# A change to a kernel

A Trainium2 kernel in raw Bass. Each change is traced through the code before it is run; then its result is given, and at the end why.

## The inputs

From the reference program:

~~~python
D_MODEL = 1024
BATCH = 1
SEQ = 128
DEPTH = 1
DEC_BATCH = 1
DEC_SEQ = 256
PAST_LEN = 128
GRID_W = 64
M_HEADS = 16
M_HEAD_DIM = 64
M_INNER = M_HEADS * M_HEAD_DIM
M_GROUPS = 2
M_STATE = 128
M_CONV = 5
M_CHUNK = 128
M_XBC = M_INNER + 2 * M_GROUPS * M_STATE
M_COLS = M_INNER + M_XBC + 2 * M_HEADS
R_HEADS = 16
R_HEAD_DIM = 64
R_INNER = R_HEADS * R_HEAD_DIM
R_DECAY_RANK = 64
R_ICLR_RANK = 64
R_GATE_RANK = 128
R_COLS = 3 * R_INNER + 2 * R_DECAY_RANK + 2 * R_ICLR_RANK + R_GATE_RANK
R_SPLITS = (R_INNER, 2 * R_INNER, 3 * R_INNER, 3 * R_INNER + 2 * R_DECAY_RANK,
            3 * R_INNER + 2 * R_DECAY_RANK + 2 * R_ICLR_RANK)
MIX_WIDTH = M_INNER + R_INNER
IN_COLS = M_COLS + R_COLS
E_GROUPS = 4
E_PER_GROUP = 8
N_EXPERTS = E_GROUPS * E_PER_GROUP
E_TOP_K = 2
D_EXPERT = 256
NORM_EPS = 1e-6
GN_EPS = 64e-5
kernel_name = "hybrid_ssd_rwkv7_hmoe_diffusion_step"
~~~

The reference program's inputs, by name, type and shape:

~~~text
x_prompt: float32 [1, 128, 1024]
x_sample: float32 [1, 256, 1024]
state_ssm_fwd: float32 [1, 1, 16, 64, 128]
state_ssm_bwd: float32 [1, 1, 16, 64, 128]
state_wkv_fwd: float32 [1, 1, 16, 64, 64]
state_wkv_bwd: float32 [1, 1, 16, 64, 64]
c: float32 [1, 1024]
c_ctx: float32 [1024]
w_ada: float32 [1, 1024, 6144]
b_ada: float32 [1, 6144]
norm1_w: float32 [1, 1024]
w_in: float32 [1, 1024, 6048]
m_conv_w: float32 [1, 5, 1536]
m_conv_b: float32 [1, 1536]
m_dt_bias: float32 [1, 2, 16]
m_a_log: float32 [1, 2, 16]
m_d_skip: float32 [1, 16]
m_norm_w: float32 [1, 1024]
r_mu: float32 [1, 3456]
r_w0: float32 [1, 2, 1024]
r_w_up: float32 [1, 2, 64, 1024]
r_a0: float32 [1, 2, 1024]
r_a_up: float32 [1, 2, 64, 1024]
r_g_up: float32 [1, 128, 1024]
r_k_k: float32 [1, 1024]
r_k_a: float32 [1, 1024]
r_r_k: float32 [1, 16, 64]
r_ln_w: float32 [1, 1024]
r_ln_b: float32 [1, 1024]
w_out: float32 [1, 2048, 1024]
norm2_w: float32 [1, 1024]
moe_w_grp: float32 [1, 1024, 4]
moe_b_grp: float32 [1, 4]
moe_w_exp: float32 [1, 1024, 32]
moe_b_exp: float32 [1, 32]
moe_w_gate: float32 [1, 32, 1024, 256]
moe_w_up: float32 [1, 32, 1024, 256]
moe_w_down: float32 [1, 32, 256, 1024]
final_norm_w: float32 [1024]
~~~

## The kernel

This version passes the check below. Parts that the changes do not touch are left out, as marked.

~~~python
from contextlib import ExitStack
import concourse.bass as bass
from concourse import mybir
ALU = mybir.AluOpType
ACT = mybir.ActivationFunctionType
AX = mybir.AxisListType
F32 = mybir.dt.float32
I32 = mybir.dt.int32
U32 = mybir.dt.uint32
ds = bass.ds
P = 128
D = 1024
KT = D // P
NTILE = 3
T = NTILE * P
GRID = 64
BLK = 512
HM, PM, NS = 16, 64, 128
XBC = 12
DTC = 2560
RC = 2592
RT = 27
RING = 3
# ... lines 24 to 33 left out
V1N = 115
ADA_N = [0, 1, 2, 3, 5, 7, 9, 10, 12, 13, 15, 16]
# ... lines 36 to 42 stand in the diff
    def did(self, ins):
        ins.then_inc(self.sem, 1)
        self.n += 1
        return self.n
    def wait(self, n=None):
        self.eng.wait_ge(self.sem, self.n if n is None else n)
    def do(self, ins):
        self.did(ins)
        self.wait()
class LoopChain:
    def __init__(self, eng, sem, i, per):
        self.eng, self.sem, self.i, self.per, self.n = eng, sem, i, per, 0
    def did(self, ins):
        ins.then_inc(self.sem, 1)
        self.n += 1
        return self.n
    def wait(self, n=None):
        self.eng.wait_ge(self.sem, self.i * self.per + (self.n if n is None else n))
    def do(self, ins):
        self.did(ins)
        self.wait()
    def end(self):
        assert self.n == self.per, (self.n, self.per)
def program(nc, a, out):
    ctx = ExitStack()
    with ctx:
        def sb(name, shape, dt=F32):
# ... lines 70 to 72 left out
        ps = ctx.enter_context(nc.psum_tensor("ps", [P, 8, 512], F32))
        ident = sb("ident", [P, P])
        ones = sb("ones", [P, P])
        bones = sb("bones", [P, P])
        tri = sb("tri", [P, 4, P])
# ... lines 78 to 91 left out
        mum = sb("mum", [P, 7, RT])
        kam = sb("kam", [P, KT])
        drow = sb("drow", [P, 32 + 32 + 16])
# ... lines 95 to 99 left out
        la = sb("la", [P, NTILE, 32])
        ecs = sb("ecs", [P, 288])
        wdt = sb("wdt", [P, KT, 32])
        ring_a = sb("ring_a", [P, RING * KT * BLK])
        um_a = sb("um_a", [P, RT, T])
        mixm = sb("mixm", [P, KT, T])
        hT = sb("hT", [P, KT, T])
        misc = sb("misc", [P, 12288])
        ring = ring_a[:, :].rearrange("p (s k c) -> p s k c", s=RING, k=KT)
        xt = misc[:, 0:3072].rearrange("p (j c) -> p j c", j=NTILE)
        zs = misc[:, 3072:6144].rearrange("p (j c) -> p j c", j=NTILE)
        xs = misc[:, 6144:9216].rearrange("p (j c) -> p j c", j=NTILE)
        btm = misc[:, 9216:9984].rearrange("p (j c) -> p j c", j=NTILE)
        bct = misc[:, 9984:11520].rearrange("p (i t) -> p i t", i=4)
        scratch = sb("scratch", [P, 2048 + 2 * BLK])
        raw = scratch[:, 0:784].rearrange("p (b t) -> p b t", b=2)
# ... lines 116 to 132 stand in the diff
            n = 1
            for x in shape:
# ... lines 135 to 165 left out
        eps_rms = sb("eps_rms", [P, 1])
# ... lines 167 to 180 left out
        r0all = sb("r0all", [P, 8, 2, 64])
        sall = sb("sall", [P, 8, 2, 64])
        wkv_in = scratch[0:64, 0:2048].rearrange("p (d c) -> p d c", d=2)
        s_small = sem("small_loads")
        s_x = sem("x_loaded")
        w_in_slot = [sem(f"block_in_slot_{i}") for i in range(RING)]
# ... lines 187 to 200 left out
        xn_ready = sem("x_normalised")
        xT_ps = sem("x_transposed")
        hT_ready = sem("h_ready")
        proj = sem("projection_in_psum")
        proj_read = sem("projection_read")
        conv_acc = sem("conv_summed")
        conv_out = sem("conv_silu_done")
        conv_T = sem("conv_transposed")
        conv_tm = sem("conv_token_major")
        mix0 = sem("mix_started")
        dve_c = sem("dve_steps")
        dve_r = sem("dve_mix_steps")
        act_c = sem("act_steps")
        dt_ps = sem("dt_in_psum")
        out_done = sem("outputs_written")
        masks_ready = sem("inverse_constants_ready")
        dt_in = sem("softplus_input_ready")
        dt_ln = sem("softplus_log_ready")
        la_ready = sem("la_ready")
        cs_ps = sem("mamba_products_in_psum")
        cs_exp = sem("decay_factors_ready")
        score_ok = sem("scores_and_carried_states_ready")
        st_loaded = sem("ssm_states_loaded")
        st0_ok = sem("ssm_states_ready")
        xdw_ok = sem("weighted_x_ready")
        cst_ps = sem("chunk_states_in_psum")
        cst_out = sem("prompt_states_copied")
        lam_ok = sem("masked_la_ready")
        seg_ps = sem("segment_sums_in_psum")
        seg_exp = sem("segment_decays_ready")
        g_ok = sem("decayed_scores_ready")
        y_ps = sem("mamba_y_in_psum")
        y_sb = sem("mamba_y_read")
        off_ps = sem("state_y_in_psum")
        off_rd = sem("state_y_read")
        gated = sem("mamba_y_gated")
        ysq = sem("mamba_squares_and_roots")
        mroot = sem("mamba_roots_ready")
        ynorm = sem("mamba_y_normalised")
        ynorm_d = sem("mamba_y_last_half_normalised")
        yT_ps = sem("mamba_y_transposed")
        yT_sb = sem("mamba_mix_ready")
        act_m = sem("act_mamba_steps")
        dve_l = sem("dve_mamba_loop_steps")
        up_loaded = sem("up_projections_loaded")
        wkv_loaded = sem("wkv_states_loaded")
        wkv_T = sem("wkv_states_transposed")
        wkv_ok = sem("wkv_states_ready")
# ... lines 249 to 286 left out
        fin_sb = sem("wkv_final_copied")
        dve_w = sem("dve_wkv_steps")
# ... lines 289 to 298 stand in the diff
            elif n in X_N:
                eng.wait_ge(proj, 4 * (X_N.index(n) + 1))
            elif n in Z_N:
                eng.wait_ge(proj, XBC + 3 * (Z_N.index(n) + 1))
            else:
                eng.wait_ge(proj, XBC + 6 + min(4 * (n - R + 1), RT))
# ... lines 305 to 308 left out
        def block_source(n):
# ... lines 310 to 316 left out
            else:
                c = RC + BLK * (n - R)
# ... lines 319 to 326 stand in the diff
        def aux_bank(n, width):
            return ps[:, 6 + n % 2, 0:width]
# ... lines 329 to 338 left out
        def keep_warm(pe, place, n):
            for _ in range(n):
                pe.matmul(place, ident[:, :], ident[:, :], start=True, stop=True)
# ... lines 342 to 906 left out
        gcol_ok = sem("gate_columns_ready")
# ... lines 908 to 944 left out
        def wout_block(q):
            if q == 0:
                return at(um_f, 8 * T, 4, D)
            return ring[:, q - 1].rearrange("p k c -> p (k c)").rearrange("p (k c) -> p k c", k=4)
        def wout_ready(eng, q):
# ... lines 950 to 956 stand in the diff
            for t in range(8):
# ... lines 958 to 963 left out
        def expert_gate_up(sp, n, b, experts, used=None):
            if late(n, 2):
                sp.wait_ge(gu_ps, n - 1 if used is None else used)
# ... lines 967 to 971 left out
        def expert_down(sp, n, b, experts, used=None):
# ... lines 973 to 986 left out
        def gate_up(pe, n, b, before=2):
# ... lines 988 to 1027 left out
        def rows_copy(dve, n, b, before=2):
# ... lines 1029 to 1032 left out
        def hidden_mul(dve, m, b, before=2):
# ... lines 1034 to 1037 left out
        def hidden_copy(dve, m, b, before=2):
# ... lines 1039 to 1042 left out
        def silu_gate(act, n, b, before=2):
# ... lines 1044 to 1076 left out
        def _(sp):
            sp.dma_start(crows[0:8, :], a["c_ctx"].rearrange("(t p) -> t p", p=P)).then_inc(s_cond, 16)
# ... lines 1079 to 1106 stand in the diff
            for i, w in enumerate(ups):
                sp.dma_start(stw[:, i, :], w[:, 0:P]).then_inc(up_loaded, 16)
            with sp.Fori(0, 7) as c:
                sp.wait_ge(aux_ps, c * 12 + 9)
                for i, w in enumerate(ups):
                    sp.dma_start(stw[:, i, :], w[:, ds(c * P + P, P)]).then_inc(up_loaded, 16)
# ... lines 1113 to 1171 left out
        def _(pool):
# ... lines 1173 to 1192 left out
            for l in range(5):
                b = 1 << l
                for up in range(2):
                    v = lvl_w[:, l, up, :].rearrange("p (n h b) -> p n h b", h=2, b=b)[:, :, up, :]
                    chain.do(pool.memset(v, 1.0))
                    lo = 0 if up else -b
# ... lines 1199 to 1202 left out
            for q in range(4):
# ... lines 1204 to 1208 left out
                for x in range(3):
                    o = 128 * d + 32 * (q % 2)
                    ins = pool.tensor_copy(merge[r, x, o:o + 128].rearrange("p (h c) -> p h c", h=2)[:, :, 0:32],
                                     ident[r, r].unsqueeze(1).to_broadcast([32, 2, 32]))
            ins.then_inc(masks_ready, 1)
# ... lines 1214 to 1234 stand in the diff
                "p s (h t) -> p s h t", h=2)
            pool.wait_ge(v_ok, 1)
            chain.do(pool.memset(slots_m[64:128, :, :, 0:64], 0.0))
            pool.memset(slots_m[0:64, :, :, 192:256], 0.0).then_inc(masks_ready, 1)
            pool.wait_ge(masks_ready, 2)
            def identities(c):
                for s in range(3):
                    if c:
                        pool.wait_ge(inv_ps, c * 15 - 15 + (6 + s + 1))
                    pool.sem_inc(idle, 1)
                    pool.tensor_copy(xcT[s].rearrange("p a b q -> p (a b) q"),
                                     i32[:, :].unsqueeze(1).to_broadcast([P, 4, 32])).then_inc(i4_ok, 1)
# ... lines 1247 to 1288 left out
        def _(pe):
# ... lines 1290 to 1331 left out
            def project(n, c, t):
                for k in range(KT):
                    mm = pe.matmul(ps[:, t % 4 if isinstance(t, int) else t, 0:T],
                                   slot(n)[:, k, P * c:P * c + P], hT[:, k, :],
                                   start=(k == 0), stop=(k == KT - 1))
                return mm
# ... lines 1338 to 1366 left out
            for i in range(6):
# ... lines 1368 to 1374 left out
                mm.then_inc(proj, 1)
# ... lines 1376 to 1383 left out
            for j in range(NTILE):
                for k in range(KT):
# ... lines 1386 to 1429 stand in the diff
                        mm = pe.matmul(ps[:, b + i // 4, P * (i % 4):P * (i % 4) + P], xdw[:, job % 2, P * i:P * i + P],
                                       btm[:, j, P * grp:P * grp + P], start=True, stop=True)
                else:
                    for grp in range(2):
# ... lines 1434 to 1492 stand in the diff
            pe.sem_inc(aux_ps, 2)
            for n in range(KSQ, BONUS + 1):
# ... lines 1495 to 1499 left out
            pe.sem_inc(aux_ps, 2)
# ... lines 1501 to 1514 left out
            for q in range(4):
# ... lines 1516 to 1525 left out
                for k, j in steps:
                    kk_ = 4 * q + k
                    src = mixm[:, kk_, :] if kk_ < 8 else um_a[:, kk_ - 8, :]
# ... lines 1529 to 1597 left out
        def _(act):
# ... lines 1599 to 1626 left out
            def conv_silu(t):
                act.wait_ge(conv_acc, t + 1)
                bias = pv0[:, V0["conv_b"] + t:V0["conv_b"] + t + 1]
                for o, i, n in ((0, 0, P), (P, P + 2, T - P)):
                    src = acc[:, t % 2, i:i + n]
                    dst = bct[:, t - 8, o:o + n] if t >= 8 else src
# ... lines 1633 to 1642 left out
            for i in range(6):
                act.wait_ge(proj, XBC + i + 1)
                n, j = i // 3, i % 3
                ins = act.activation(zs[:, j, BLK * n:BLK * n + BLK], ps[:, i % 4, :], ACT.Silu)
                ins.then_inc(proj_read, 1)
                if j == 2:
# ... lines 1649 to 1710 stand in the diff
                act.activation(mixm[:, t, :], ps[:, t, 0:T], ACT.Copy, scale=pv1[:, c:c + 1]).then_inc(yT_sb, 1)
            act.wait_ge(yT_sb, 8)
            act.sem_inc(aux_act, 1)
# ... lines 1714 to 1783 left out
        def _(dve):
# ... lines 1785 to 1821 left out
            W = T + 2
# ... lines 1823 to 1839 left out
            def token_major(t):
# ... lines 1841 to 1843 left out
                dst = xs[:, :, P * t:P * t + P] if t < 8 else btm[:, :, P * (t - 8):P * (t - 8) + P]
# ... lines 1845 to 1863 left out
            dve.scalar_tensor_tensor(la[:, :, :], dt[:, :, :], -1.0,
                                     drow[:, 32:64].unsqueeze(1).to_broadcast([P, NTILE, 32]),
                                     ALU.mult, ALU.mult).then_inc(la_ready, 1)
# ... lines 1867 to 1870 left out
            chain.do(dve.tensor_tensor(aff2[:, :, :], aff2[:, :, :],
                                   pv1[:, V1["norm2"]:V1["norm2"] + 8].unsqueeze(2).to_broadcast([P, 8, 2]), ALU.mult))
            for i, lo in enumerate((16, 40)):
# ... lines 1874 to 1990 stand in the diff
                dve.tensor_scalar(mixm[:, t, :], ps[:, t, 0:T], pv1[:, c:c + 1], None, ALU.mult).then_inc(yT_sb, 1)
            dve.sem_inc(aux_dve, 1)
            dve.sem_inc(yo_rd, 3)
            dve.sem_inc(pair_ok, 1)
            dve.wait_ge(wkv_ok, 1)
# ... lines 1996 to 1999 left out
            dve.sem_inc(aux_dve, 1)
# ... lines 2001 to 2156 left out
~~~

## The check

Each version is built for the chip and then run in the instruction-level simulator with its race detector on. The run must end, and the outputs must be finite and agree with the reference within bounds. A version can fail by a data race, a semaphore race, a deadlock, NaN or inf, wrong values, a read of memory that it has not written, or a refusal by the build. The simulator fills memory that was never written with NaN and refuses most reads of bytes that still belong to an earlier tile.

## Change 1, to the kernel above

~~~diff
--- before.py
+++ after.py
@@ -36,7 +36,7 @@
 ADA_COLS = [0, 1, 2, 3, 6, 7, 8, 9, 4, 5, 10, 11]
 X_N, Z_N, R = [4, 6, 8], [11, 14], 17
 N_BLOCKS = R + 7
-OFF = ((1, 0, 0), (1, 1, 1), (2, 1, 0), (2, 0, 1))
+OFF = {1: ((0, 0), (1, 1)), 2: ((1, 0), (0, 1))}
 class Chain:
     def __init__(self, eng, sem):
         self.eng, self.sem, self.n = eng, sem, 0
@@ -116,17 +116,20 @@
         acc = scratch[:, 784:1568].rearrange("p (b t) -> p b t", b=2)
         adas = scratch[:, 2048:3072].rearrange("p (b c) -> p b c", b=2)
         ring_s = [ring_a[:, 4096 * i:4096 * (i + 1)] for i in range(RING)]
-        st_in = ring_s[2][:, 0:2048].rearrange("p (d i n) -> p d i n", d=2, i=8)
+        st_tiles = um_a[:, :, :].rearrange("p i t -> p (i t)")[:, 21 * T:21 * T + 2048]
+        st_in = st_tiles.rearrange("p (d i n) -> p d i n", d=2, i=8)
+        st_out = st_tiles.rearrange("p (d i n) -> p d i n", d=2, i=8)
+        msc = ring_s[2][:, 0:1536].rearrange("p (d i q) -> p d i q", d=2, i=6)
+        yoff = ring_s[2][:, 1536:2048]
         st0 = ring_s[2][:, 2048:4096].rearrange("p (d c) -> p d c", d=2)
-        st1 = ring_s[0][:, 0:2048].rearrange("p (d c) -> p d c", d=2)
-        xdw = ring_s[0][:, 2048:4096].rearrange("p (b c) -> p b c", b=2)
-        msc = ring_s[1][:, 0:1536].rearrange("p (d i q) -> p d i q", d=2, i=6)
-        yoff = ring_s[1][:, 1536:2048]
-        st_out = ring_s[1][:, 2048:4096].rearrange("p (d i n) -> p d i n", d=2, i=8)
+        xdw = scratch[:, 0:2048].rearrange("p (b c) -> p b c", b=2)
+        st1 = xdw
+        xd = scratch[:, 2048:3072].rearrange("p (b d c) -> p b d c", b=2, d=2)
+        wkv_ld = ring_s[1][0:64, 2048:4096].rearrange("p (d c) -> p d c", d=2)
         hT_flat = hT[:, :, :].rearrange("p k t -> p (k t)")
-        lam = hT_flat.rearrange("p (b i s) -> p b i s", b=NTILE, i=8)
+        lam = mixm[:, :, :].rearrange("p k t -> p (k t)").rearrange("p (b i s) -> p b i s", b=NTILE, i=8)
         seg = misc[:, 0:3072].rearrange("p (b i s) -> p b i s", b=NTILE, i=8)
-        sq = misc[:, 2048:2560]
+        sq = misc[:, 11520:12032]
         mstat = sb("mstat", [P, 24])
         def at(flat, o, *shape):
             names = "abcd"[:len(shape)]
@@ -289,10 +292,16 @@
         dve_p = sem("dve_preparation_steps")
         dve_q = sem("dve_group_norm_steps")
         idle = sem("idle")
+        def slot_of(n):
+            return n % RING if n < R else (n - R) % 2
         def slot(n):
-            return ring[:, n % RING]
+            return ring[:, slot_of(n)]
+        def fills(n):
+            return sum(slot_of(i) == slot_of(n) for i in range(n + 1))
         def block_ready(eng, n):
-            eng.wait_ge(w_in_slot[n % RING], 16 * (n // RING + 1))
+            eng.wait_ge(w_in_slot[slot_of(n)], 16 * fills(n))
+        def block_before(n):
+            return max(i for i in range(n) if slot_of(i) == slot_of(n))
         def block_used(eng, n):
             if n in ADA_N:
                 eng.wait_ge(ada_ps, ADA_N.index(n) + 1)
@@ -319,8 +328,16 @@
                 return w_in_v[:, :, c:min(c + BLK, RC + RT * P)]
             return w_in_v[:, :, c:c + BLK]
         QUADS = [(q, j) for q in range(2) for j in range(NTILE)]
-        def y_place(n):
-            return ps[:, 6 + n % 2, 0:256]
+        UNIT_AT = {5 + i: u for i, u in enumerate((0, 1, 2, 3, 4, 5, 6, 7, None, None, 8, 9, 10, 11, None, None))
+                   if u is not None}
+        OFF_AT = {13: (0, 1), 14: (0, 2), 19: (1, 1), 20: (1, 2)}
+        def unit(u):
+            q, j = QUADS[u % 6]
+            return u // 6, q, j
+        def seg_banks(s):
+            return 2 + 2 * ((s - 5) % 2)
+        def y_place(u):
+            return ps[:, 6 + u % 2, 0:256]
         TJ = ((1, 2), (0, 0), (2, 1))
         UNITS = ((0, 1), (1, 2), (0, 0), (1, 0))
         MEAN, VAR, KSQ, W_UP, A_UP, V_T, G_UP, BE_T, KAP_T, BONUS = 0, 1, 2, 3, 5, 7, 8, 9, 10, 11
@@ -950,7 +967,7 @@
             if q == 0:
                 eng.wait_ge(wout0_in, 16)
             else:
-                eng.wait_ge(w_in_slot[q - 1], 16 * (N_BLOCKS // RING + 1))
+                eng.wait_ge(w_in_slot[q - 1], 16 * (sum(slot_of(n) == q - 1 for n in range(N_BLOCKS)) + 1))
         def gate_rows(pe, m):
             if m:
                 pe.wait_ge(gate_ok, m)
@@ -1079,28 +1096,28 @@
             sp.dma_start(crows[8:16, :], a["c"].rearrange("a (t p) -> (a t) p", p=P)).then_inc(s_cond, 16)
             for n in range(N_BLOCKS):
                 if n >= RING:
-                    block_used(sp, n - RING)
+                    block_used(sp, block_before(n))
                 src = block_source(n)
-                sp.dma_start(slot(n)[:, :, 0:src.shape[2]], src).then_inc(w_in_slot[n % RING], 16)
+                sp.dma_start(slot(n)[:, :, 0:src.shape[2]], src).then_inc(w_in_slot[slot_of(n)], 16)
                 if n == 2:
                     sp.dma_start(xt[:, 0, :], a["x_prompt"][0]).then_inc(s_x, 16)
                     sp.dma_start(xt[:, 1:3, :], a["x_sample"][0].rearrange("(j p) c -> p j c", p=P)).then_inc(s_x, 16)
                 if n == X_N[0]:
                     sp.dma_start(wdt[:, :, :], w_in_v[:, :, DTC:DTC + 32]).then_inc(s_wdt, 16)
+                if n == R + 1:
+                    for d, name in enumerate(("state_ssm_fwd", "state_ssm_bwd")):
+                        sp.dma_start(st_in[:, d], a[name][0, 0].rearrange("(i h) p n -> (h p) i n", h=2)).then_inc(st_loaded, 16)
+                if n == R + 2:
+                    for d in range(2):
+                        sp.wait_ge(cst_out, d + 1)
+                        sp.dma_start(out[2 + d][0, 0].rearrange("(i h) p n -> (h p) i n", h=2), st_out[:, d]).then_inc(out_done, 16)
             sp.wait_ge(rconst, 1)
             zsrc = zrow[0:16, :].unsqueeze(1)
             sp.dma_start(y_dram[NG * P:N_GROUPS * P, :].rearrange("(p r) (s c) -> p (r s) c", p=16, c=P),
                          zsrc.to_broadcast([16, (N_GROUPS - NG) * D // 16, P])).then_inc(zero_ok, 16)
-            sp.wait_ge(proj, XBC + 6 + RT)
-            for d, name in enumerate(("state_ssm_fwd", "state_ssm_bwd")):
-                sp.dma_start(st_in[:, d], a[name][0, 0].rearrange("(i h) p n -> (h p) i n", h=2)).then_inc(st_loaded, 16)
-            for d in range(2):
-                sp.wait_ge(cst_out, d + 1)
-                sp.dma_start(out[2 + d][0, 0].rearrange("(i h) p n -> (h p) i n", h=2), st_out[:, d]).then_inc(out_done, 16)
-            sp.wait_ge(conv_tm, 10)
-            sp.wait_ge(conv_out, XBC)
+            sp.wait_ge(proj, XBC + 6 + 24)
             for d, name in enumerate(("state_wkv_fwd", "state_wkv_bwd")):
-                sp.dma_start(wkv_in[:, d, :].rearrange("v (h n) -> v h n", h=16),
+                sp.dma_start(wkv_ld[:, d, :].rearrange("v (h n) -> v h n", h=16),
                              a[name][0, 0].rearrange("h v n -> v h n")).then_inc(wkv_loaded, 16)
             ups = [a["r_w_up"][0].rearrange("d r c -> (d r) c"), a["r_a_up"][0].rearrange("d r c -> (d r) c"),
                    a["r_g_up"][0]]
@@ -1214,21 +1231,23 @@
             pool.wait_ge(vec_t, 1)
             pool.memset(zrow[:, :], 0.0).then_inc(rconst, 1)
             pool.wait_ge(la_ready, 1)
-            pool.wait_ge(proj, XBC + 6 + RT)
-            with pool.Fori(0, 2) as grp:
-                for n, (q, j) in enumerate(QUADS):
-                    pool.wait_ge(seg_ps, grp * 6 + (n + 1))
-                    for d in range(2):
-                        ins = pool.tensor_tensor(
-                            lam[:, j, 4 * d:4 * d + 4, :],
-                            tri[:, 2 - 2 * d, :].unsqueeze(1).to_broadcast([P, 4, P]),
-                            la[:, j, ds(grp * 8 + (16 * d + 4 * q), 4)].unsqueeze(2).to_broadcast([P, 4, P]),
-                            ALU.mult)
-                    ins.then_inc(lam_ok, 1)
+            pool.wait_ge(masks_ready, 1)
+            for u in range(12):
+                grp, q, j = unit(u)
+                if u >= 3:
+                    pool.wait_ge(seg_ps, u - 2)
+                for d in range(2):
+                    h = 16 * d + 8 * grp + 4 * q
+                    ins = pool.tensor_tensor(
+                        lam[:, j, 4 * d:4 * d + 4, :],
+                        tri[:, 2 - 2 * d, :].unsqueeze(1).to_broadcast([P, 4, P]),
+                        la[:, j, h:h + 4].unsqueeze(2).to_broadcast([P, 4, P]),
+                        ALU.mult)
+                ins.then_inc(lam_ok, 1)
+            pool.wait_ge(proj_read, XBC + 6 + RT)
             pool.wait_ge(off_ps, 8)
-            pool.wait_ge(cst_out, 2)
-            pool.wait_ge(seg_ps, 15)
             pool.wait_ge(gated, 6)
+            pool.wait_ge(wkv_T, 1)
             pool.sem_inc(idle, 1)
             pool.tensor_copy(v_c, um_a[:, 16, :]).then_inc(v_ok, 1)
             slots_m = ring_a[:, :].rearrange("p (s x) -> p s x", s=RING)[:, :, 1536:2048].rearrange(
@@ -1386,44 +1405,35 @@
                     mm = pe.matmul(ps[:, 7, 32 * j:32 * j + 32], hT[:, k, P * j:P * j + P], wdt[:, k, :],
                                    start=(k == 0), stop=(k == KT - 1))
             mm.then_inc(dt_ps, 1)
-            with pe.Fori(0, 2) as r:
-                for n in range(RING):
-                    pe.wait_ge(w_in_slot[(R + n) % RING], r * 16 + 16 * ((R + n) // RING + 1))
-                    for c in range(4):
-                        pe.wait_ge(proj_read, r * 12 + (XBC + 6 + 4 * n + c - 3))
-                        mm = project(R + n, c, (XBC + 6 + 4 * n + c) % 4)
-                        mm.then_inc(proj, 1)
-            block_ready(pe, R + 6)
-            for c in range(3):
-                pe.wait_ge(proj_read, XBC + 6 + 24 + c - 3)
-                mm = project(R + 6, c, XBC + 6 + 24 + c)
-                mm.then_inc(proj, 1)
-            pe.wait_ge(proj_read, XBC + 6 + RT)
-            pe.wait_ge(conv_tm, 10)
-            pe.sem_inc(seg_ps, 3)
-            pe.sem_inc(y_ps, 3)
-            pe.wait_ge(la_ready, 1)
-            for i, (m, lo) in enumerate(((1, 0), (3, 16), (2, 0), (0, 16))):
-                pe.matmul(ps[:, 7, 48 * i:48 * i + 48], tri[:, m, :], la[:, :, lo:lo + 16], start=True, stop=True)
-            pe.matmul(ps[:, 7, 192:288], ones[:, :], la[:, :, :], start=True, stop=True).then_inc(cs_ps, 1)
-            for i in range(6):
-                j, grp = i // 2, i % 2
-                mm = pe.matmul(ps[:, 4 + i // 4, P * (i % 4):P * (i % 4) + P], bct[:, grp, P * j:P * j + P],
-                               bct[:, 2 + grp, P * j:P * j + P], start=True, stop=True)
-            mm.then_inc(cs_ps, 1)
-            pe.wait_ge(st_loaded, 32)
-            for d in range(2):
-                for i in range(8):
-                    mm = pe.transpose(ps[:, 2 * d + i // 4, P * (i % 4):P * (i % 4) + P], st_in[:, d, i, :], ident[:, :])
-            mm.then_inc(cs_ps, 1)
-            for job in range(4):
+            def decay_sums():
+                pe.wait_ge(la_ready, 1)
+                for i, (m, lo) in enumerate(((1, 0), (3, 16), (2, 0), (0, 16))):
+                    pe.matmul(ps[:, 7, 48 * i:48 * i + 48], tri[:, m, :], la[:, :, lo:lo + 16], start=True, stop=True)
+                pe.matmul(ps[:, 7, 192:288], ones[:, :], la[:, :, :], start=True, stop=True).then_inc(cs_ps, 1)
+            def scores():
+                pe.wait_ge(conv_tm, 10)
+                pe.wait_ge(conv_out, XBC)
+                for i in range(6):
+                    j, grp = i // 2, i % 2
+                    mm = pe.matmul(ps[:, 4 + i // 4, P * (i % 4):P * (i % 4) + P], bct[:, grp, P * j:P * j + P],
+                                   bct[:, 2 + grp, P * j:P * j + P], start=True, stop=True)
+                mm.then_inc(cs_ps, 1)
+            def states_in():
+                pe.wait_ge(st_loaded, 32)
+                for d in range(2):
+                    if d == 1:
+                        pe.wait_ge(score_ok, 1)
+                    for i in range(8):
+                        mm = pe.transpose(ps[:, 2 + 2 * d + i // 4, P * (i % 4):P * (i % 4) + P], st_in[:, d, i, :], ident[:, :])
+                mm.then_inc(cs_ps, 1)
+            def chunk_states(job):
                 d, j = job % 2, (0, 0, 1, 2)[job]
                 pe.wait_ge(xdw_ok, job + 1)
                 if job == 0:
                     pe.wait_ge(st0_ok, 1)
                 if job >= 2:
                     pe.wait_ge(cst_out, job - 1)
-                b = 2 * d
+                b = 2 + 2 * d
                 if job < 2:
                     for i in range(8):
                         grp = i // 4
@@ -1434,59 +1444,76 @@
                         mm = pe.matmul(ps[:, b + grp, :], btm[:, j, P * grp:P * grp + P],
                                        xdw[:, job % 2, BLK * grp:BLK * grp + BLK], start=True, stop=True)
                 mm.then_inc(cst_ps, 1)
-            pe.wait_ge(score_ok, 2)
-            def seg_sums(grp, n):
-                j = QUADS[n][1]
-                pe.wait_ge(lam_ok, grp * 6 + (n + 1))
-                pe.wait_ge(seg_exp, grp * 6 + (n + 1))
+            def banks_free(s):
+                if s - 2 in UNIT_AT:
+                    pe.wait_ge(seg_exp, UNIT_AT[s - 2] + 1)
+                elif s - 2 in OFF_AT:
+                    pe.wait_ge(off_rd, 2 * sorted(OFF_AT).index(s - 2) + 2)
+                else:
+                    pe.wait_ge(score_ok, 2)
+            def seg_sums(s, u):
+                j = unit(u)[2]
+                pe.wait_ge(lam_ok, u + 1)
+                banks_free(s)
                 for d in range(2):
                     for h in range(4):
-                        mm = pe.matmul(ps[:, 2 * j + d, P * h:P * h + P], lam[:, j, 4 * d + h, :],
+                        mm = pe.matmul(ps[:, seg_banks(s) + d, P * h:P * h + P], lam[:, j, 4 * d + h, :],
                                        tri[:, 1 + 2 * d, :], start=True, stop=True)
                 mm.then_inc(seg_ps, 1)
-            def y_heads(grp, n):
-                q, j = QUADS[n]
-                pe.wait_ge(g_ok, grp * 6 + (n + 1))
-                pe.wait_ge(y_sb, grp * 6 + (n + 1))
+            def y_heads(u):
+                j = unit(u)[2]
+                pe.wait_ge(g_ok, u + 1)
+                if u >= 2:
+                    pe.wait_ge(y_sb, u - 1)
+                elif u == 1:
+                    pe.wait_ge(cs_exp, 1)
+                else:
+                    pe.wait_ge(gcol_ok, 1)
                 for h in range(4):
-                    mm = pe.matmul(y_place(n)[:, 64 * h:64 * h + 64], seg[:, j, h, :],
-                                   xs[:, j, ds(grp * BLK + 64 * (4 * q + h), 64)], start=True, stop=True)
+                    for d in range(2):
+                        mm = pe.matmul(y_place(u)[:, 64 * h:64 * h + 64], seg[:, j, 4 * d + h, :],
+                                       xd[:, u % 2, d, 64 * h:64 * h + 64], start=(d == 0), stop=(d == 1))
                 mm.then_inc(y_ps, 1)
-            with pe.Fori(0, 2) as grp:
-                for n in range(len(QUADS)):
-                    seg_sums(grp, n)
-                    if n >= 2:
-                        y_heads(grp, n - 2)
-                y_heads(grp, 4)
-                y_heads(grp, 5)
-            pe.wait_ge(seg_exp, 12 + 3)
-            for o, (j, d, src) in enumerate(OFF):
-                pe_src = (st0, st1)[src]
-                for grp in range(2):
-                    i = 2 * o + grp
-                    if i >= 4:
-                        pe.wait_ge(off_rd, i - 3)
-                    pe.matmul(ps[:, i % 4, :], bct[:, 2 + grp, P * j:P * j + P], pe_src[:, d, BLK * grp:BLK * grp + BLK],
-                              start=True, stop=True).then_inc(off_ps, 1)
+            def state_y(s):
+                grp, j = OFF_AT[s]
+                banks_free(s)
+                for i, (d, src) in enumerate(OFF[j]):
+                    pe.matmul(ps[:, seg_banks(s) + i, :], bct[:, 2 + grp, P * j:P * j + P],
+                              (st0, st1)[src][:, d, BLK * grp:BLK * grp + BLK], start=True, stop=True).then_inc(off_ps, 1)
+            for t in range(RT):
+                if t % 4 == 0:
+                    block_ready(pe, R + t // 4)
+                pe.wait_ge(proj_read, XBC + 6 + t - 1)
+                project(R + t // 4, t % 4, t % 2).then_inc(proj, 1)
+                if t == 1:
+                    decay_sums()
+                    scores()
+                elif t == 2:
+                    states_in()
+                elif t in (3, 4):
+                    chunk_states(2 * t - 6)
+                    chunk_states(2 * t - 5)
+                if t in UNIT_AT:
+                    seg_sums(t, UNIT_AT[t])
+                elif t in OFF_AT:
+                    state_y(t)
+                if t - 1 in UNIT_AT:
+                    y_heads(UNIT_AT[t - 1])
             pe.wait_ge(wkv_loaded, 32)
+            pe.wait_ge(y_sb, 12)
             for d in range(2):
                 for i in range(8):
-                    mm = pe.transpose(ps[:, 4 + d, 64 * i:64 * i + 64], wkv_in[:, d, P * i:P * i + P], ident[0:64, 0:64])
+                    mm = pe.transpose(ps[:, 6 + d, 64 * i:64 * i + 64], wkv_ld[:, d, P * i:P * i + P], ident[0:64, 0:64])
             mm.then_inc(wkv_T, 1)
-            pe.wait_ge(y_sb, 14)
-            keep_warm(pe, ps[:, 7, 384:512], 24)
             pe.wait_ge(off_rd, 8)
-            pe.wait_ge(wkv_ok, 1)
-            for j in range(NTILE):
-                pe.wait_ge(ynorm, j + 1)
-                if j == NTILE - 1:
-                    pe.wait_ge(ynorm_d, 1)
-                for t in range(8):
+            pe.wait_ge(ynorm, 6)
+            pe.wait_ge(proj_read, XBC + 6 + RT)
+            for t in range(8):
+                if t == 6:
+                    pe.wait_ge(wkv_ok, 1)
+                for j in range(NTILE):
                     mm = pe.transpose(ps[:, t, P * j:P * j + P], xs[:, j, P * t:P * t + P], ident[:, :])
-                    if j == NTILE - 1:
-                        mm.then_inc(yT_ps, 1)
-                if j < NTILE - 1:
-                    keep_warm(pe, ps[:, 7, 384:512], 12)
+                mm.then_inc(yT_ps, 1)
             pe.wait_ge(yT_sb, 8)
             pe.wait_ge(wd_ok, 1)
             pe.wait_ge(masks_ready, 2)
@@ -1649,62 +1676,70 @@
                     ada_copy(8 + 2 * n)
                     ada_copy(9 + 2 * n)
             act.wait_ge(dt_in, 1)
+            act.preload_act_table_set("natural_log_exp_and_others")
             act.activation(drow[:, 32:64], drow[:, 32:64], ACT.Exp)
             act.activation(dtmp[:, :, :], dtmp[:, :, :], ACT.Exp).then_inc(act_m, 1)
             act.wait_ge(act_m, 1)
             act.activation(dtl[:, :, :], dtmp[:, :, :], ACT.Ln, bias=1.0).then_inc(dt_ln, 1)
             act.wait_ge(vec_ready, 1)
             act.wait_ge(masks_ready, 1)
-            with act.Fori(0, 6) as r:
-                for c in range(4):
-                    t = r * 4 + c
-                    act.wait_ge(proj, r * 4 + (XBC + 6 + c + 1))
-                    act.activation(um_a[:, ds(t, 1), :], ps[:, (XBC + 6 + c) % 4, 0:T], ACT.Copy,
-                                   scale=mum[:, 0, ds(t, 1)]).then_inc(mix0, 1)
-            for t in range(24, RT):
+            def mix_start(t):
                 act.wait_ge(proj, XBC + 6 + t + 1)
-                act.activation(um_a[:, t, :], ps[:, (XBC + 6 + t) % 4, 0:T], ACT.Copy,
-                               scale=mum[:, 0, t:t + 1]).then_inc(mix0, 1)
-            act.sem_inc(seg_exp, 3)
-            act.wait_ge(cs_ps, 1)
-            act.activation(ecs[:, :], ps[:, 7, 0:288], ACT.Exp).then_inc(cs_exp, 1)
-            act.wait_ge(cs_ps, 3)
+                if t == 21:
+                    act.wait_ge(out_done, 32)
+                act.activation(um_a[:, t, :], ps[:, t % 2, 0:T], ACT.Copy, scale=mum[:, 0, t:t + 1]).then_inc(mix0, 1)
+            def decays():
+                act.wait_ge(cs_ps, 1)
+                act.activation(ecs[:, :], ps[:, 7, 0:288], ACT.Exp).then_inc(cs_exp, 1)
+            def states_copy():
+                act.wait_ge(cs_ps, 3)
+                for d in range(2):
+                    ins = act.activation(st0[:, d, :].rearrange("p (b c) -> p b c", b=2), ps[:, 2 + 2 * d:4 + 2 * d, :], ACT.Copy)
+                ins.then_inc(st0_ok, 1)
+            def prompt_states():
+                for d in range(2):
+                    act.wait_ge(cst_ps, d + 1)
+                    act.activation(st_out[:, d, :, :].rearrange("p (b i) n -> p b (i n)", b=2), ps[:, 2 + 2 * d:4 + 2 * d, :],
+                                   ACT.Copy).then_inc(cst_out, 1)
+            def seg_exps(s, u):
+                act.wait_ge(seg_ps, u + 1)
+                if u >= 3:
+                    act.wait_ge(y_ps, u - 2)
+                act.activation(seg[:, unit(u)[2], :, :].rearrange("p (d h) q -> p d (h q)", d=2),
+                               ps[:, seg_banks(s):seg_banks(s) + 2, :], ACT.Exp).then_inc(seg_exp, 1)
+            def norm(n):
+                grp, j = n // 3, n % 3
+                act.wait_ge(gated, n + 1)
+                xv = xs[:, j, BLK * grp:BLK * grp + BLK]
+                act.activation(sq[:, :], xv, ACT.Square, accum_out=mstat[:, n:n + 1]).then_inc(ysq, 1)
+                act.wait_ge(ysq, 2 * n + 1)
+                act.activation(mstat[:, 6 + n:7 + n], mstat[:, n:n + 1], ACT.Ln, scale=1.0 / BLK,
+                               bias=eps_rms[:, 0:1]).then_inc(ysq, 1)
+                act.wait_ge(ysq, 2 * n + 2)
+                act.activation(mstat[:, 12 + n:13 + n], mstat[:, 6 + n:7 + n], ACT.Exp, scale=-0.5).then_inc(mroot, 1)
+                act.wait_ge(mroot, n + 1)
+                act.activation(xv, xv, ACT.Copy, scale=mstat[:, 12 + n:13 + n]).then_inc(ynorm, 1)
+            act.wait_ge(xn_ready, 1)
+            NORM_AT = {11: (0,), 15: (1,), 16: (2,), 19: (3,), 21: (4,), 22: (5,)}
+            for t in range(RT):
+                mix_start(t)
+                if t == 1:
+                    decays()
+                elif t == 2:
+                    states_copy()
+                elif t == 3:
+                    prompt_states()
+                if t in UNIT_AT:
+                    seg_exps(t, UNIT_AT[t])
+                for n in NORM_AT.get(t, ()):
+                    norm(n)
+            act.wait_ge(wkv_T, 1)
             for d in range(2):
-                ins = act.activation(st0[:, d, :].rearrange("p (b c) -> p b c", b=2), ps[:, 2 * d:2 * d + 2, :], ACT.Copy)
-            ins.then_inc(st0_ok, 1)
-            for d in range(2):
-                act.wait_ge(cst_ps, d + 1)
-                act.activation(st_out[:, d, :, :].rearrange("p (b i) n -> p b (i n)", b=2), ps[:, 2 * d:2 * d + 2, :],
-                               ACT.Copy).then_inc(cst_out, 1)
-            act.wait_ge(xn_ready, 1)
-            with act.Fori(0, 2) as grp:
-                for n, (q, j) in enumerate(QUADS):
-                    act.wait_ge(seg_ps, grp * 6 + (n + 4))
-                    act.wait_ge(y_ps, grp * 6 + (n + 1))
-                    act.activation(seg[:, j, :, :].rearrange("p (d h) q -> p d (h q)", d=2),
-                                   ps[:, 2 * j:2 * j + 2, :], ACT.Exp).then_inc(seg_exp, 1)
+                ins = act.activation(r0all[:, :, d, :], ps[:, 6 + d, :].rearrange("p (i v) -> p i v", v=64), ACT.Copy)
+            ins.then_inc(wkv_ok, 1)
+            act.wait_ge(proj_read, XBC + 6 + RT)
             act.activation(um_a[:, 24, :], um_a[:, 24, :], ACT.Tanh)
             act.activation(um_a[:, 26, :], um_a[:, 26, :], ACT.Sigmoid).then_inc(wd_ok, 1)
-            act.wait_ge(wkv_T, 1)
-            for d in range(2):
-                ins = act.activation(r0all[:, :, d, :], ps[:, 4 + d, :].rearrange("p (i v) -> p i v", v=64), ACT.Copy)
-            ins.then_inc(wkv_ok, 1)
-            for j in range(NTILE):
-                for grp in range(2):
-                    act.wait_ge(gated, 2 * j + grp + 1)
-                    act.activation(sq[:, :], xs[:, j, BLK * grp:BLK * grp + BLK], ACT.Square,
-                                   accum_out=mstat[:, 2 * j + grp:2 * j + grp + 1]).then_inc(ysq, 1)
-                    act.wait_ge(ysq, 3 * j + grp + 1)
-                act.activation(mstat[:, 6 + 2 * j:8 + 2 * j], mstat[:, 2 * j:2 * j + 2], ACT.Ln,
-                               scale=1.0 / BLK, bias=eps_rms[:, 0:1]).then_inc(ysq, 1)
-                act.wait_ge(ysq, 3 * j + 3)
-                act.activation(mstat[:, 12 + 2 * j:14 + 2 * j], mstat[:, 6 + 2 * j:8 + 2 * j], ACT.Exp,
-                               scale=-0.5).then_inc(mroot, 1)
-                act.wait_ge(mroot, j + 1)
-                for grp in range(2 if j < NTILE - 1 else 1):
-                    xv = xs[:, j, BLK * grp:BLK * grp + BLK]
-                    ins = act.activation(xv, xv, ACT.Copy, scale=mstat[:, 12 + 2 * j + grp:13 + 2 * j + grp])
-                ins.then_inc(ynorm, 1)
             for t in range(1, 8, 2):
                 act.wait_ge(yT_ps, t + 1)
                 c = V1["m_norm"] + t
@@ -1874,117 +1909,114 @@
                 ins = dve.tensor_tensor(gcol[:, 8 * i:8 * i + 8, :], ps[:, 6, 64 + 16 * i:80 + 16 * i].rearrange("p (t v) -> p t v", v=2),
                                         pv0[:, lo:lo + 8].unsqueeze(2).to_broadcast([P, 8, 2]), ALU.add)
             ins.then_inc(gcol_ok, 1)
-            def mix(c, t, mus, step):
-                u = ps[:, c, 0:T]
-                o = um_a[:, t, :] if isinstance(t, int) else um_a[:, ds(t, 1), :].rearrange("p a t -> p (a t)")
+            def mix(t):
+                dve.wait_ge(mix0, t + 1)
+                u, o = ps[:, t % 2, 0:T], um_a[:, t, :]
                 ug = u[:, P:T].rearrange("p (r w) -> p r w", w=GRID)
                 og = o[:, P:T].rearrange("p (r w) -> p r w", w=GRID)
-                parts = [(o[:, 1:P], u[:, 0:P - 1], 5), (o[:, 0:P - 1], u[:, 1:P], 6),
-                         (og[:, :, 1:], ug[:, :, :-1], 1), (og[:, :, :-1], ug[:, :, 1:], 2),
+                parts = [(og[:, :, 1:], ug[:, :, :-1], 1), (o[:, 1:P], u[:, 0:P - 1], 5),
+                         (og[:, :, :-1], ug[:, :, 1:], 2), (o[:, 0:P - 1], u[:, 1:P], 6),
                          (o[:, P + GRID:T], u[:, P:T - GRID], 3), (o[:, P:T - GRID], u[:, P + GRID:T], 4)]
                 for i, (dst, src, m) in enumerate(parts):
-                    step(dve.scalar_tensor_tensor(dst, src, mus(m), dst, ALU.mult, ALU.add), i)
-            with dve.Fori(0, 6) as r:
-                lc = LoopChain(dve, dve_r, r, 20)
-                for c in range(4):
-                    t = r * 4 + c
-                    dve.wait_ge(mix0, r * 4 + (c + 1))
-                    def step(ins, i):
-                        if i < 5:
-                            lc.do(ins)
-                        else:
-                            ins.then_inc(proj_read, 1)
-                    mix((XBC + 6 + c) % 4, t, lambda m: mum[:, m, ds(t, 1)], step)
-                lc.end()
-            for t in range(24, RT):
-                dve.wait_ge(mix0, t + 1)
-                def step(ins, i):
-                    if i < 5:
-                        chain.do(ins)
-                    else:
-                        ins.then_inc(proj_read, 1)
-                mix((XBC + 6 + t) % 4, t, lambda m: mum[:, m, t:t + 1], step)
-            dve.sem_inc(y_sb, 2)
-            dve.wait_ge(cs_exp, 1)
-            for d in range(2):
-                w = ecs[:, 96 + 48 * d:144 + 48 * d].rearrange("p (j h) -> p j h", j=NTILE)
-                ins = dve.tensor_tensor(w, w, dt[:, :, 16 * d:16 * d + 16], ALU.mult)
-            chain.do(ins)
-            dve.wait_ge(proj, XBC + 6 + RT)
-            dve.wait_ge(cs_ps, 2)
-            for d in range(2):
-                for b, n in ((0, 4), (1, 2)):
-                    ins = dve.tensor_tensor(msc[:, d, 4 * b:4 * b + n, :],
-                                            ps[:, 4 + b, 0:P * n].rearrange("p (i q) -> p i q", i=n),
-                                            tri[:, 1 + 2 * d, :].unsqueeze(1).to_broadcast([P, n, P]), ALU.mult)
-            ins.then_inc(score_ok, 1)
+                    if 2 <= i:
+                        dve.wait_ge(dve_r, t * 5 + (i if i == 5 else i - 1))
+                    ins = dve.scalar_tensor_tensor(dst, src, mum[:, m, t:t + 1], dst, ALU.mult, ALU.add)
+                    ins.then_inc(dve_r if i < 5 else proj_read, 1)
             def heads(ap):
                 return ap.rearrange("p (h c) -> p h c", c=PM)
-            for job in range(4):
+            def masked_scores():
+                dve.wait_ge(cs_exp, 1)
+                for d in range(2):
+                    w = ecs[:, 96 + 48 * d:144 + 48 * d].rearrange("p (j h) -> p j h", j=NTILE)
+                    ins = dve.tensor_tensor(w, w, dt[:, :, 16 * d:16 * d + 16], ALU.mult)
+                chain.do(ins)
+                dve.wait_ge(proj, XBC + 6)
+                dve.wait_ge(cs_ps, 2)
+                for d in range(2):
+                    for b, n in ((0, 4), (1, 2)):
+                        ins = dve.tensor_tensor(msc[:, d, 4 * b:4 * b + n, :],
+                                                ps[:, 4 + b, 0:P * n].rearrange("p (i q) -> p i q", i=n),
+                                                tri[:, 1 + 2 * d, :].unsqueeze(1).to_broadcast([P, n, P]), ALU.mult)
+                ins.then_inc(score_ok, 1)
+            def weighted_x(job):
                 d, j = job % 2, (0, 0, 1, 2)[job]
                 if job >= 2:
                     dve.wait_ge(cst_ps, job - 1)
+                else:
+                    dve.wait_ge(conv_out, XBC)
                 w = ecs[:, 96 + 48 * d + 16 * j:96 + 48 * d + 16 * j + 16]
                 dve.tensor_tensor(heads(xdw[:, job % 2, :]), heads(xs[:, j, :]),
                                   w.unsqueeze(2).to_broadcast([P, HM, PM]), ALU.mult).then_inc(xdw_ok, 1)
-            dve.wait_ge(st0_ok, 1)
-            for d in range(2):
-                j = 1 + d
-                dec = ecs[:, 192 + 32 * j + 16 * d:192 + 32 * j + 16 * d + 16]
-                chain.do(dve.tensor_tensor(heads(st1[:, d, :]), heads(st0[:, d, :]),
-                                       dec.unsqueeze(2).to_broadcast([P, HM, PM]), ALU.mult))
-                dve.wait_ge(cst_ps, 3 + d)
-                st1v = st1[:, d, :].rearrange("p (b c) -> p b c", b=2)
-                ins = dve.tensor_tensor(st1v, st1v, ps[:, 2 * d:2 * d + 2, :], ALU.add)
-            ins.then_inc(score_ok, 1)
-            def decayed_scores(grp, n, lc):
-                q, j = QUADS[n]
-                dve.wait_ge(seg_exp, grp * 6 + (n + 4))
+            def next_states():
+                dve.wait_ge(st0_ok, 1)
                 for d in range(2):
-                    for h in range(4):
-                        ins = dve.scalar_tensor_tensor(
-                            seg[:, j, 4 * d + h, :], seg[:, j, 4 * d + h, :], dt[:, j, ds(grp * 8 + (16 * d + 4 * q + h), 1)],
-                            msc[:, d, ds(grp + 2 * j, 1), :].rearrange("p a q -> p (a q)"), ALU.mult, ALU.mult)
-                lc.do(ins)
-                both_dirs = seg[:, j, :, :].rearrange("p (d h) q -> p d (h q)", d=2)
-                dve.tensor_tensor(both_dirs[:, 0], both_dirs[:, 0], both_dirs[:, 1], ALU.add).then_inc(g_ok, 1)
-            def y_add(grp, n, lc):
-                q, j = QUADS[n]
-                dve.wait_ge(y_ps, grp * 6 + (n + 4))
-                xv = xs[:, j, ds(grp * BLK + 256 * q, 256)]
-                lc.do(dve.tensor_tensor(heads(xv), heads(xv),
-                                        drow[:, ds(grp * 8 + (64 + 4 * q), 4)].unsqueeze(2).to_broadcast([P, 4, PM]), ALU.mult))
-                dve.tensor_tensor(xv, xv, y_place(n), ALU.add).then_inc(y_sb, 1)
-            with dve.Fori(0, 2) as grp:
-                lc = LoopChain(dve, dve_l, grp, 12)
-                for n in range(len(QUADS)):
-                    decayed_scores(grp, n, lc)
-                    if n >= 2:
-                        y_add(grp, n - 2, lc)
-                y_add(grp, 4, lc)
-                y_add(grp, 5, lc)
-                lc.end()
-            dve.wait_ge(y_sb, 14)
-            def gate(j):
-                for grp in range(2):
-                    xv = xs[:, j, BLK * grp:BLK * grp + BLK]
-                    dve.tensor_tensor(xv, xv, zs[:, j, BLK * grp:BLK * grp + BLK], ALU.mult).then_inc(gated, 1)
-            gate(0)
-            for o, (j, d, _) in enumerate(OFF):
-                for grp in range(2):
-                    i = 2 * o + grp
-                    dve.wait_ge(off_ps, i + 1)
+                    j = 1 + d
+                    dec = ecs[:, 192 + 32 * j + 16 * d:192 + 32 * j + 16 * d + 16]
+                    dve.wait_ge(cst_ps, 3 + d)
+                    chain.do(dve.tensor_tensor(heads(st1[:, d, :]), heads(st0[:, d, :]),
+                                           dec.unsqueeze(2).to_broadcast([P, HM, PM]), ALU.mult))
+                    st1v = st1[:, d, :].rearrange("p (b c) -> p b c", b=2)
+                    ins = dve.tensor_tensor(st1v, st1v, ps[:, 2 + 2 * d:4 + 2 * d, :], ALU.add)
+                ins.then_inc(score_ok, 1)
+            def decayed_scores(u):
+                grp, q, j = unit(u)
+                if u >= 2:
+                    dve.wait_ge(y_ps, u - 1)
+                h, c = 8 * grp + 4 * q, BLK * grp + 256 * q
+                dve.tensor_tensor(xd[:, u % 2, :, :].rearrange("p d (h c) -> p d h c", c=PM),
+                                  heads(xs[:, j, c:c + 256]).unsqueeze(1).to_broadcast([P, 2, 4, PM]),
+                                  dt[:, j, :].rearrange("p (d h) -> p d h", d=2)[:, :, h:h + 4].unsqueeze(3).to_broadcast(
+                                      [P, 2, 4, PM]), ALU.mult)
+                dve.wait_ge(seg_exp, u + 1)
+                for d in range(2):
+                    sv = seg[:, j, 4 * d:4 * d + 4, :]
+                    ins = dve.tensor_tensor(sv, sv, msc[:, d, grp + 2 * j, :].unsqueeze(1).to_broadcast([P, 4, P]), ALU.mult)
+                ins.then_inc(g_ok, 1)
+            def y_add(u):
+                grp, q, j = unit(u)
+                dve.wait_ge(y_ps, u + 1)
+                h, c = 64 + 8 * grp + 4 * q, BLK * grp + 256 * q
+                xv = xs[:, j, c:c + 256]
+                chain.do(dve.tensor_tensor(heads(xv), heads(xv), drow[:, h:h + 4].unsqueeze(2).to_broadcast([P, 4, PM]),
+                                           ALU.mult))
+                dve.tensor_tensor(xv, xv, y_place(u), ALU.add).then_inc(y_sb, 1)
+            def gate(grp, j):
+                dve.wait_ge(y_sb, 6 * grp + 3 + j + 1)
+                xv = xs[:, j, BLK * grp:BLK * grp + BLK]
+                dve.tensor_tensor(xv, xv, zs[:, j, BLK * grp:BLK * grp + BLK], ALU.mult).then_inc(gated, 1)
+            def state_y_add(s):
+                grp, j = OFF_AT[s]
+                dve.wait_ge(y_sb, 6 * grp + 3 + j + 1)
+                for i, (d, _) in enumerate(OFF[j]):
+                    n = 2 * sorted(OFF_AT).index(s) + i + 1
+                    dve.wait_ge(off_ps, n)
                     f = ecs[:, 48 * d + 16 * j + 8 * grp:48 * d + 16 * j + 8 * grp + 8]
-                    dve.tensor_tensor(heads(yoff[:, :]), heads(ps[:, i % 4, :]),
+                    dve.tensor_tensor(heads(yoff[:, :]), heads(ps[:, seg_banks(s) + i, :]),
                                       f.unsqueeze(2).to_broadcast([P, 8, PM]), ALU.mult).then_inc(off_rd, 1)
-                    dve.wait_ge(off_rd, i + 1)
+                    dve.wait_ge(off_rd, n)
                     xv = xs[:, j, BLK * grp:BLK * grp + BLK]
                     chain.do(dve.tensor_tensor(xv, xv, yoff[:, :], ALU.add))
-                if o % 2:
-                    gate(j)
-            dve.wait_ge(mroot, 3)
-            xv = xs[:, 2, BLK:2 * BLK]
-            dve.tensor_scalar(xv, xv, mstat[:, 17:18], None, ALU.mult).then_inc(ynorm_d, 1)
+            for t in range(RT):
+                mix(t)
+                if t == 1:
+                    masked_scores()
+                elif t == 2:
+                    weighted_x(0)
+                    weighted_x(1)
+                elif t == 3:
+                    weighted_x(2)
+                    weighted_x(3)
+                elif t == 4:
+                    next_states()
+                if t in UNIT_AT:
+                    decayed_scores(UNIT_AT[t])
+                if t - 1 in UNIT_AT:
+                    y_add(UNIT_AT[t - 1])
+                if t in OFF_AT:
+                    state_y_add(t)
+                    gate(*OFF_AT[t])
+                if t - 1 in UNIT_AT and UNIT_AT[t - 1] % 6 == 3:
+                    gate(UNIT_AT[t - 1] // 6, 0)
             for t in range(0, 8, 2):
                 dve.wait_ge(yT_ps, t + 1)
                 c = V1["m_norm"] + t
~~~

### Trace

1. Hunks in order.
- `OFF` becomes a dict.
- Aliases move: `st_in`/`st_out` to `um_a` from 21*T, `msc`/`yoff` to slot 2, `xdw` and `st1` to `scratch[0:2048]`, `xd` to `scratch[2048:3072]`, `wkv_ld` to slot 1, `lam` to `mixm`, `sq` to `misc[11520:12032]`.
- `slot_of`, `fills`, `block_before` replace modulo RING; `UNIT_AT`, `OFF_AT`, `seg_banks` and the new `y_place` appear.
- The `wout_ready` count changes.
- SP: state loads and stores move into the block loop, and the wkv load waits for a lower count.
- Pool: 12 unrolled `lam` units, and new waits before `v_c`.
- PE: one RT loop with projections in banks 0/1, states and segments in 2..5, y in 6/7.
- ACT: an interleaved loop, per-unit norms, and a table preload.
- DVE: an interleaved loop, a new `mix` chain, and `xd`.

2. Slots. Blocks 17..23 take slots 0,1,0,1,0,1,0. The previous holders of 17 and 18 are 15 and 16, both in `ADA_N`, so `block_used` waits for their ada work. Block 19 waits for block 17, `proj` 18+4=22. Block 23 waits for 21, `proj` 38. `fills(17)` = 6+1 = 7 and `fills(18)` = 7. For wout, slot 0 has 6+4=10 fills, then 11; slot 1 has 6+3, then 10; slot 2 has 5, then 6. Each count is one past the last block.

3. Slot 2 is last filled by block 14. Is it read out before `msc` is written? `masked_scores` waits `proj` XBC+6 = 18, all Z products. ACT writes `st0` after `cs_ps` 3, later in PE order. This closes.

4. State tiles. 21*384=8064, plus 2048 is 10112, within 10368. `st_loaded` 32 needs both loads complete. PE transposes, then `cs_ps` 3; ACT waits for it before `st_out` overwrites `st_in`. The stores follow `cst_out` 1 and 2. ACT writes tile 21 only after `out_done` 32. The printed lines show no earlier increment of `out_done`. Earlier users of these `um_a` bytes are left out.

5. Can SP block the loop? At n=19 it first issues block 19, then waits `cst_out` 2. That needs PE through t=3, which uses only block 17. Block 18 is already issued, so blocks for t=0..11 are in hand. Block 20 follows later. No cycle.

6. Projection banks. Tile t waits `proj_read` 17+t. At t=0 that is Z tile 4 in bank 0, and at t=1 Z tile 5 in bank 1. Could `mix(0)` supply the 18th count? It follows `mix0` 1, which ACT issues after all its Z reads in a strict FIFO, so the order holds. At t=2 the value 19 means `mix(0)` finished; at t=26 the value 43 means `mix(24)`. Same parity in each case.

7. First trips.
- t=1: PE issues sums into bank 7 after `la_ready` and scores into banks 4/5 after `conv_tm` 10. ACT `decays` gives `cs_exp`; DVE gives `score_ok` 1.
- t=2: PE transposes d=0 into banks 2/3, then waits `score_ok` 1 before banks 4/5. ACT copies `st0`. DVE writes both `xdw` halves after `conv_out` 12, so `acc` reads by ACT are finished; PE's reads of it are behind DVE's own token-major steps.
- t=3: jobs 0,1 use banks 2..5 after `st0_ok`. ACT drains them.
- t=4: jobs 2,3 wait `cst_out` 1 and 2. DVE had waited `cst_ps` 1 and 2 to rewrite `xdw`.

8. `st1 = xdw` is in-place reuse. Does a store into `st1[:, 0]` precede job 2's read? `next_states` waits `cst_ps` 3+d before each write. Job 3 reads `xdw[:, 1]` and has count 4. The final add raises `score_ok` to 2, and PE waits for it at s=5 through `banks_free` (3 is in neither map). Closed for all later reads of `st1`.

9. Segments. Units 0..7 stand at t=5..12, 8..11 at 15..18, and state products at 13,14,19,20. s=7 waits `seg_exp` 1; s=13 waits unit 6's exp, 7; s=15 waits `off_rd` 2; s=16 waits 4; s=19 waits 11; s=20 waits 12. Banks alternate 2/3 and 4/5. Each bank pair is thus read before rewriting.

10. `lam` slot j is u%3. Pool for u=3 waits `seg_ps` 1 and for u=11 waits 9. `seg`: ACT for u=3 waits `y_ps` 1, for u=11 waits 9. `xd`: DVE for u=2 waits `y_ps` 1, the last reader of buffer 0. For the first `xd` write over `adas`, DVE has already read the results for `gcol`. Earlier `mixm` users are unseen.

11. Arithmetic. Formerly the score was multiplied by dt per source token and both directions were added. Now `xd` carries dt and PE sums d=0 and d=1 with `start=(d == 0)`. The Trainium skill says a first matmul clears a bank's bits, not data; head h is complete before h+1 starts, so nothing is lost. `msc` index `grp + 2 * j` matches i=2j+grp. The `OFF` triples match the old ones. The `xd` operation has three free dims, and the Trainium skill names `s3s3d3_tt` as three 3-D patterns, so it fits.

12. Same-engine reads on DVE. The Trainium skill says a read after a write needs a semaphore. `msc` reaches DVE again through `score_ok`, PE, `cs_ps` 3, `st0_ok`. In `mix`, i=2 waits 5t+1 (part 0), i=3 waits 5t+2 (part 1), i=4 waits 5t+3 (part 2), i=5 waits 5t+5 (part 4). The four image parts are 0,2,4,5 and the two prompt parts 1,3, so each chain is ordered. `yoff` is fenced by `off_rd` and `chain.do`. `y_add` to `gate` is fenced by `y_sb`: gate(0,0) 4, state (0,1) 5, (0,2) 6, then 10, 11, 12.

13. Y banks. Unit 0 in bank 6 waits `gcol_ok`; unit 1 in bank 7 waits `cs_exp`; u=2 waits `y_sb` 1; u=11 waits 10. At t=13 PE issues state products, then unit 7's y; DVE adds unit 7, then takes the products. No circular wait.

14. Norms. Gates come at DVE t=9,13,14,17,19,20 in order (0,0),(0,1),(0,2),(1,0),(1,1),(1,2), agreeing with n+1. ACT norms at 11,15,16,19,21,22 each trail the gate. `ysq` waits 2n+1 and 2n+2 match two increments; `mroot` n+1; `mstat` columns reach 17 of 24. `ynorm` totals 6, as PE awaits.

15. Tail. `wkv_ld` in slot 1: SP waits `proj` 42, tile 23, the last tile from block 22. PE writes banks 6/7 after `y_sb` 12. Output transposes await `off_rd` 8, `ynorm` 6, `proj_read` 45, and `wkv_ok` before bank 6. Pool's `v_c` copy now awaits 45, `off_ps` 8, `gated` 6 and `wkv_T`. These also cover the slot pieces that `slots_m` overwrites, `yoff` included. The `stw` loads now follow 42 rather than 45; the place of `stw` is left out.

16. `preload_act_table_set` names a set with exp and ln; its builder rules are not printed. Space grows by no new allocation.

17. No fault follows from the printed lines. The riskiest new access is `st1` written over `xdw`, closed by `dve.wait_ge(cst_ps, 3 + d)`. The remaining doubt is unseen aliases of `mixm`, `stw`, the `um_a` tail and `misc` above 11520. The forecast is a pass.

Verdict before the run: it passes the check (chance of passing: 77 in 100).

### Result

The version passed the check. It also gave the right result on a Trainium2 chip.

## Why change 1 passed

A near version failed with a data race:

~~~text
RaceCondition: Serialization hazard (Pool instruction with Q7 core 0 reading SBUF partitions 32-47 then Pool instruction with Q7 core 2 reading SBUF partitions 32-47): the earlier instruction is Pool instruction #60 and engine Pool is only synchronized with Pool instructions through #50 when the current instruction issues; two Q7 cores both reading, or both writing, the same 16 SBUF partitions at the same time can corrupt data and hang the Pool engine (seen on trn2 hardware). Make the Pool engine wait for the earlier instruction's completion before it issues the current one.
Earlier instruction:
[cut]
~~~

From that version to this one:

~~~diff
--- before.py
+++ after.py
@@ -1232,4 +1232,5 @@
             pool.memset(zrow[:, :], 0.0).then_inc(rconst, 1)
             pool.wait_ge(la_ready, 1)
+            pool.wait_ge(masks_ready, 1)
             for u in range(12):
                 grp, q, j = unit(u)
~~~

The place that could most easily break is Pool's first `lam` product. Earlier Pool copies into `merge` run on the 32 partitions of `r`, while the `lam` products cover all `P` partitions. The message counts cores from the operand's start: core 0 reads partitions 32-47 in the earlier instruction and core 2 reads the same ones in the later. The message's rule decides the case: Pool must wait for the earlier instruction's completion before issuing the later one.

The old code was protected indirectly. `pool.wait_ge(proj, XBC + 6 + RT)` needs 45 projections. These need `proj_read` from DVE mixes, which need ACT's `mix0`, and ACT issues those after `act.wait_ge(masks_ready, 1)`. The last `merge` copy raises that semaphore.

The change moves `lam` earlier and drops this wait. `pool.wait_ge(masks_ready, 1)` restores the order directly. The near version differs only by lacking it, and there Pool was synchronized through #50 while the earlier reader was #60. That #60 is one of the `merge` copies is likely, as the pair is cut from the message. The near version on a chip: not run. This version passed both the check and the chip.

The trace in hindsight. The forecast was right, but the deciding Pool hazard was never examined. Step 1 lists for Pool "12 unrolled `lam` units, and new waits before `v_c`" and omits the added `pool.wait_ge(masks_ready, 1)`. For Pool's `lam` products, step 10 checks only the reuse of their slots, and step 17 names `st1` over `xdw` as the riskiest access.

The recount agrees on wout fills 11, 10 and 6, `proj` 22, 38 and 42, `proj_read` 43 and 45, the `banks_free` values and the five `dve_r` steps per tile.

Steps 4, 10, 15, 16 and 17 left doubts on unprinted lines: `out_done`, users of `mixm`, `stw`, the `um_a` tail, `misc`, and the table preload. The pass settles them for the check, as it does the operand shape in step 11.

To carry over. When a change moves Pool work earlier or drops a wait in front of it, check whether that wait also ordered Pool against its own earlier instructions whose operands start at another partition, since different Q7 cores may then touch the same 16 partitions.
